# A change to a kernel

A Trainium2 kernel in raw Bass. Each change is traced through the code before it is run; then its result is given, and at the end why.

## The inputs

From the reference program:

~~~python
D_MODEL = 1024
BATCH = 1
SEQ = 1024
DEPTH = 1
DEC_BATCH = 8
DEC_SEQ = 1
PAST_LEN = 4096
PAGE_SIZE = 128
ATTN_WIDTH = D_MODEL // 2
POOL_WIDTH = D_MODEL - ATTN_WIDTH
N_HEADS = 8
HEAD_DIM = ATTN_WIDTH // N_HEADS
POOL_WINDOWS = (2, 4, 8, 16)
N_POOL_GROUPS = len(POOL_WINDOWS)
POOL_GROUP_DIM = POOL_WIDTH // N_POOL_GROUPS
POOL_STATE_LEN = max(POOL_WINDOWS) - 1
D_FF = -(-8 * D_MODEL // 768) * 256
IN_COLS = 3 * ATTN_WIDTH + N_HEADS + POOL_WIDTH
QBLOCK = 128
DEEPNORM_ALPHA = (2.0 * DEPTH) ** 0.25
DEEPNORM_BETA = (8.0 * DEPTH) ** -0.25
LN_EPS = 1e-5
NEG_INF = -1e30
kernel_name = "hymba_fox_poolformer_deepnorm_step"
~~~

The reference program's inputs, by name, type and shape:

~~~text
x_prompt: float32 [1, 1024, 1024]
x_sample: float32 [8, 1, 1024]
cache_k: float32 [1, 320, 128, 8, 64]
cache_v: float32 [1, 320, 128, 8, 64]
cache_logf: float32 [1, 320, 128, 8]
state_pool: float32 [1, 8, 15, 512]
page_table: int32 [8, 32]
w_in: float32 [1, 1024, 2056]
b_f: float32 [1, 8]
w_pool: float32 [1, 4, 128, 128]
pool_scale: float32 [1, 512]
w_o: float32 [1, 1024, 1024]
ln1_g: float32 [1, 1024]
ln1_b: float32 [1, 1024]
w_gate: float32 [1, 1024, 2816]
w_up: float32 [1, 1024, 2816]
w_down: float32 [1, 2816, 1024]
ln2_g: float32 [1, 1024]
ln2_b: float32 [1, 1024]
~~~

## The kernel

This version passes the check below. Parts that the changes do not touch are left out, as marked.

~~~python
from contextlib import ExitStack
import numpy as np
import concourse.bass as bass
from concourse import mybir
F32 = mybir.dt.float32
F32R = mybir.dt.float32r
I32 = mybir.dt.int32
U32 = mybir.dt.uint32
ALU = mybir.AluOpType
ACT = mybir.ActivationFunctionType
AX = mybir.AxisListType
P = 128
D = 1024
KC = D // P
ROWS = 1024
RT = ROWS // P
NB = 8
H = 8
HD = 64
AW = H * HD
PAIRS = H // 2
STEPS = 2 * RT
# ... lines 23 to 25 left out
CH = 4
NCH = NPAGE // CH
KP = 2
NKP = NPAGE // KP
KS = 3
KE = 4
NE = 2
EARLY = NE * NKP
POOL_PAGES = 320
DFF = 2816
FT = DFF // P
SCALE = HD ** -0.5
# ... lines 38 to 42 left out
WS = 3
# ... lines 44 to 49 left out
TILES = list(range(3 * PAIRS)) + [3 * PAIRS + g for g in reversed(range(GROUPS))]
CATORDER = (0, 1, 2, 7, 6, 5, 3, 4)
SLOTS = PAIRS * STEPS
def product_steps():
    share = [RT + 4 - s % RT for s in range(STEPS) for _ in range(2)]
    chunks, last = {}, {}
    for p in range(PAIRS):
        positions = range(3 * p + 3, 3 * p + 6) if p + 1 < PAIRS else range(3 * PAIRS, NWT)
        steps = [(n, m, k) for n in positions for m in range(3) for k in range(KC)]
        at = 0
        for c in range(2 * STEPS):
# ... lines 61 to 64 left out
            at = to
# ... lines 66 to 116 left out
def parts(kind, g):
# ... lines 118 to 145 left out
        self.eng, self.sem, self.n = eng, sem, 0
# ... lines 147 to 150 left out
def numbered(names):
    return {name: n for n, name in enumerate(names)}
def build(nc, t):
    ctx = ExitStack()
    with ctx:
        def sb(name, shape, dt=F32):
            return ctx.enter_context(nc.sbuf_tensor(name, shape, dt))
        def sem(name):
            return ctx.enter_context(nc.semaphore(name))
        XH = sb("XH", [P, KC, XW], F32R)
        XL = sb("XL", [P, KC, XW], F32R)
        WR = sb("WR", [P, WS, D])
        WH = sb("WH", [P, WS, D], F32R)
# ... lines 164 to 169 stand in the diff
        causalR = sb("causalR", [P, P], F32R)
        blkmask = sb("blkmask_sb", [P, H])
# ... lines 172 to 184 left out
        CS = sb("CS", [P, KC, NB])
        LNEW = sb("LNEW", [NB, NB, H])
# ... lines 187 to 193 stand in the diff
        dg = sb("dg", [H, H])
        rden = sb("rden", [P, 1])
# ... lines 196 to 205 left out
        PSM = ctx.enter_context(nc.psum_tensor("PSM", [P, 8, HALF], F32))
# ... lines 207 to 210 left out
        S = PSM[:, 0:2, :].rearrange("p a n -> p (a n)")
# ... lines 212 to 217 left out
        def output_weights(m):
# ... lines 219 to 221 left out
            else:
                part = (WH, WL) if m in (0, 3) else (R2, R2)
                at = 2 * (m in (1, 4))
# ... lines 225 to 238 left out
        TB = PSM[:, 4:6, :].rearrange("p a n -> p (a n)")
        OB = PSM[:, 6, :]
        B7 = PSM[:, 7, :]
        causal = GB[:].rearrange("p t h -> p (t h)")[:, 0:P]
        sc = SC[:].rearrange("p t h -> p (t h)")
        xs_raw, wf_raw = sc[:, 2 * KC * NB:3 * KC * NB], sc[:, 3 * KC * NB:]
# ... lines 245 to 256 stand in the diff
        fz, fa, fb, fnf = (AR[0:H, n * 1040:n * 1040 + FRW] for n in range(4))
# ... lines 258 to 264 stand in the diff
        EARLY_SCORES = [PR[:], PDN[:].rearrange("p a q n -> p (a q n)").rearrange("p (t h) -> p t h", h=H)]
        WIN_AT = (8 * D + 8, 9 * D + 16)
        SN = AR[0:NB, 2 * D:2 * D + NWT * P]
        UN = WR[0:STATE, 2, AW:D]
        PROD = WR[32:32 + NB, 2, AW:D]
        XR = AR[:, 4 * D:8 * D].rearrange("p (i n) -> p i n", i=HRT)
        WP = QB[:].rearrange("p (g n) -> p g n", g=GROUPS)
        STT = WR[0:NB * STATE, 2, 0:AW]
# ... lines 273 to 275 left out
        SS = gb[:, 96:128].rearrange("p (g n) -> p g n", g=GROUPS)
        SD = gb[:, 128:160].rearrange("p (g n) -> p g n", g=GROUPS)
# ... lines 278 to 283 stand in the diff
            return dst[:, m * TH:min((m + 1) * TH, ROWS)]
        KR = [AR[:, n * D:(n + 1) * D] for n in range(KS)]
        LATE_SCORES = AR[:, KS * D:(KS + 1) * D].rearrange("p (b t h) -> p b t h", b=4, t=NPAGE)
        def scores_of(b):
            return SC[:] if b < NE or b == NE + 4 else LATE_SCORES[:, (b - NE) % 5 % 4]
        VR = [AR[:, n * 2 * D:(n + 1) * 2 * D] for n in (2, 3)]
        LG, LB = AR[:, 8 * D:9 * D], AR[:, 9 * D:10 * D]
        GU = AR[:, 8 * D:9 * D]
        AM = AR[:, 9 * D:9 * D + AW]
        VS = AR[:, 9 * D + AW:10 * D]
# ... lines 294 to 296 left out
        xs1, xs2 = AR[0:NB, 6 * D:7 * D], AR[0:NB, 7 * D:8 * D]
        svec = AR[0:NB, 9 * D:10 * D]
# ... lines 299 to 302 left out
        def slots():
            return [(x, *divmod(x, STEPS)) for x in range(SLOTS + 2)]
        order, torder = ["F"], ["F", ("kn", 0)]
        for x, p, s in slots():
# ... lines 307 to 319 stand in the diff
        def raw_slot(e):
            return e % WS if e < KC + 2 * WS else 0
# ... lines 322 to 331 left out
        tb_full, tb_free = sem("tb_full"), sem("tb_free")
        ob_full, ob_free = sem("ob_full"), sem("ob_free")
        dve_chain, pool_chain = sem("dve_chain"), sem("pool_chain")
        f_z, f_t, f_u, f_l, f_done = (sem("f_" + n) for n in ("z", "t", "u", "l", "done"))
        negF_st, g_st, misc_st = sem("negF_st"), sem("g_st"), sem("misc_st")
        nf_ld = [sem("nf_ld0"), sem("nf_ld1")]
# ... lines 338 to 343 stand in the diff
        cat_hi, cat_lo = sem("cat_hi"), sem("cat_lo")
        wo_ld, wo_hi, wo_lo = sem("wo_ld"), sem("wo_hi"), sem("wo_lo")
# ... lines 346 to 353 left out
        ke_ld = [sem(f"ke_ld{n}") for n in range(KE)]
        qw_ld = [sem("qw_ld0"), sem("qw_ld1")]
        qw_used, q_st, sc_st, sc_ld = (sem(n) for n in ("qw_used", "q_st", "sc_st", "sc_ld"))
        v_ld = [sem("v_ld0"), sem("v_ld1")]
        k_mul, k_red, v_used, bank6_zero = sem("k_mul"), sem("k_red"), sem("v_used"), sem("bank6_zero")
# ... lines 359 to 364 left out
        e_ld, e_cs, e_gs, e_g1, e_sum, e_var, e_sd, e_rs, e_x1, e_t, e_xt, e_vec_ld = (
            sem("e_" + n) for n in ("ld", "cs", "gs", "g1", "sum", "var", "sd", "rs", "x1", "t", "xt", "vec_ld"))
# ... lines 367 to 369 left out
        def _(sp):
# ... lines 371 to 379 left out
            for dst, src in ((xs_raw, t["xsT"]), (wf_raw, t["wf"])):
                sp.dma_start(dst, src).then_inc(xswf_ld, 16)
            def entry(e):
# ... lines 383 to 385 left out
                if e == 1 or e > KC:
                    src = t["w_in"][TILES[0 if e == 1 else e - KC]]
                else:
                    src = t["xT"][:, max(0, e - 1), :]
                sp.dma_start(WR[:, raw_slot(e), :], src).then_inc(raw_ld[raw_slot(e)], 16)
            def row_bias(p, hh):
                sp.dma_start(NF[hh], negF_d[2 * p + hh:2 * p + hh + 1, :].to_broadcast([P, ROWS])).then_inc(nf_ld[hh], 16)
            for e in range(WS):
                entry(e)
            for dst, src in ((bfc[:], t["bf"]), (scanmask, t["scanmask"]), (cum, t["cum"]),
                             (ident[:], t["ident"]), (causal, t["causal"]), (psc[:], t["pscale"]),
                             (gumask[:], t["gumask"]), (page[:], t["page"]), (LNEW[:], t["newmask"]), (blkmask[:], t["blkmask"])):
                sp.dma_start(dst, src).then_inc(small_ld, 16)
            def query_weights(p):
                if p == 0:
                    sp.wait_ge(ent_lo, KC + WS + 1)
                elif p == 1:
                    sp.wait_ge(ent_lo, KC + 2 * WS)
                elif p == 2:
                    sp.wait_ge(qw_used, 1)
                else:
                    sp.wait_ge(ob_full, O["q", 0] + 1)
                sp.dma_start(KE_SLOTS[2 + p % 2], t["w_in"][3 * p]).then_inc(qw_ld[p % 2], 16)
            def early_keys(n):
                if n >= KE:
                    pages(n, KE_SLOTS, n % KE, t["cache_k"], ke_ld, k_red, n - KE + 1)
                else:
                    pages(n, KE_SLOTS, n, t["cache_k"], ke_ld)
            def early_scores(b):
                sp.wait_ge(k_red, NKP * (b + 1))
                sp.dma_start(SC_d[b].rearrange("p (t h) -> p t h", h=H), EARLY_SCORES[b % 2]).then_inc(sc_st, 16)
            def queries(b):
                if b >= 1:
                    sp.wait_ge(k_mul, NKP * b)
                sp.dma_start(QB[:], q_d[b:b + 1, :].to_broadcast([P, AW])).then_inc(qb_ld, 16)
# ... lines 421 to 423 left out
            for hh in range(2):
                row_bias(0, hh)
# ... lines 426 to 429 left out
            for dst, src in ((RC, t["rcnt"]), (SEL, t["sel"])):
                sp.dma_start(dst, src).then_inc(mix_ld, 16)
            query_weights(2)
            query_weights(3)
            for x, p, s in slots():
                if x == 6:
                    sp.wait_ge(tb_full, T["g", 1] + 1)
                    early_keys(0)
                    early_keys(1)
                    sp.wait_ge(ob_free, O["q", 1] + 1)
                    sp.dma_start(q_d, QB[0:NB, :]).then_inc(q_st, 16)
                    sp.wait_ge(qw_used, 2)
                    early_keys(2)
                    early_keys(3)
                    sp.wait_ge(q_st, 16)
                    queries(0)
                for n in range(2 * WS + 1, NWT):
                    if ENTRY[n - 1] + 2 == x:
                        entry(KC + n)
# ... lines 449 to 454 left out
                for n in range(KE, EARLY):
                    if ERED[n - KE] == x:
# ... lines 457 to 461 left out
                if x == ERED[-1] + 1:
                    early_scores(NE - 1)
                    sp.wait_ge(k_mul, EARLY)
                    sp.dma_start(WP, t["w_pool"]).then_inc(mix_ld, 16)
            def output_load_raw(m):
                if m >= 1:
                    sp.wait_ge(wo_lo, m)
                sp.dma_start(WR[:, 0:2, :].rearrange("p a n -> p (a n)"), t["w_o4"][OCHUNK[m]]).then_inc(wo_ld, 16)
# ... lines 470 to 474 left out
            def weight_tile(e):
# ... lines 476 to 478 left out
                sp.dma_start(WR[:, raw_weight(e), :], weight_source(kind, f)).then_inc(ffn_ld[raw_weight(e)], 16)
            sp.wait_ge(ent_lo, KC + NWT)
            sp.wait_ge(k_red, EARLY)
            output_load_raw(0)
            sp.dma_start(STT, t["state"]).then_inc(stt_ld, 16)
            output_load_raw(1)
# ... lines 485 to 492 stand in the diff
            sp.wait_ge(sn_st, 16 * 3)
            sp.wait_ge(ob_free, O["sw"] + 1)
            sp.wait_ge(tb_free, T["un"] + 1)
# ... lines 496 to 498 left out
            sp.wait_ge(g_st, 16 * NB)
# ... lines 500 to 503 left out
            sp.dma_start(LG, t["ln1_g"].to_broadcast([P, D])).then_inc(ln1_ld, 16)
            sp.dma_start(LB, t["ln1_b"].to_broadcast([P, D])).then_inc(ln1_ld, 16)
            sp.wait_ge(cat_lo, 2 * KC)
            for i in range(HRT, RT):
                sp.dma_start(ACC[:, i, :], t["x"][i * P:(i + 1) * P, :]).then_inc(x_ld, 16)
# ... lines 509 to 523 left out
            def stream_tile(n):
                if n < 2:
                    sp.wait_ge(k_red, NB * NKP)
# ... lines 527 to 598 left out
        def _(pool):
            link = Chain(pool, pool_chain)
# ... lines 601 to 655 left out
            for g in reversed(range(GROUPS)):
# ... lines 657 to 662 left out
                at = WIN_AT[0]
                link(pool.tensor_copy(AR[:, at:at + 1], u[:, 0:1]))
                ins = pool.tensor_tensor(AR[:, at + 1:at + ROWS], u[:, 1:], u[:, 0:ROWS - 1], ALU.add)
                for n in range(1, g + 1):
                    link(ins)
                    src, dst = WIN_AT[(n + 1) % 2], WIN_AT[n % 2]
# ... lines 669 to 675 left out
            for c, dst in ((1, t["k_s"]), (2, t["v_s"])):
                pool.dma_start(dst.rearrange("b (p n) -> b p n", p=PAIRS), qkv[:, c]).then_inc(sn_st, 16)
            pool.dma_start(t["p_s"][:, STATE - 1, :], SN[:, 3 * PAIRS * P:]).then_inc(sn_st, 16)
            def rest(e):
# ... lines 680 to 682 left out
                pool.tensor_tensor(lo, WR[:, raw_weight(e), :], hi.bitcast(F32), ALU.subtract).then_inc(ffn_lo, 1)
# ... lines 684 to 696 left out
            for i in range(RT - 1):
# ... lines 698 to 700 left out
                pool.tensor_tensor(ACC[:, i, :], ACC[:, i, :], LB2, ALU.add).then_inc(n2_b, 1)
        @block.scalar
        def _(act):
            def entry_hi(e):
                act.wait_ge(raw_ld[raw_slot(e)], raw_count(e))
                if e == 1 or e > KC:
# ... lines 707 to 709 left out
                    dst = WH[:, tile_slot(n), :]
                else:
                    dst = XH[:, max(0, e - 1), 0:ROWS]
                act.copy(dst, WR[:, raw_slot(e), :]).then_inc(ent_hi, 1)
            def keep(n, m):
# ... lines 715 to 717 left out
                elif 3 <= n < 3 * PAIRS:
                    kind, p = n % 3, n // 3
                    if kind == 0:
                        act.wait_ge(conv_lo, 6 * (p - 1) + 4)
                    elif kind == 2:
                        act.wait_ge(tb_full, T["vn", p - 1] + 1)
# ... lines 724 to 737 stand in the diff
                    act.copy(SST[:, TILES[n], :], third(n, m)[:, LASTW:])
                    act.copy(raw_product(n, m), third(n, m)[:, 0:LASTW]).then_inc(pt_free, 1)
            def query_hi(p, hh):
                a = slice(64 * hh, 64 * hh + 64)
                act.wait_ge(pt_free, 9 * p + 3)
                if p >= 1:
                    act.wait_ge(s_full, U["s", STEPS * (p - 1) + RT * hh + RT - 1] + 1)
                act.copy(R2[a, 3 * hh, :], QX[a, :]).then_inc(conv_hi, 1)
            def key_hi(p, hh, n):
                a, b = slice(64 * hh, 64 * hh + 64), slice(64 - 64 * hh, 128 - 64 * hh)
                act.wait_ge(pt_free, 9 * p + 6)
                if p >= 1:
# ... lines 750 to 757 stand in the diff
                act.wait_ge(tb_full, T["kn", p] + 1)
                if p >= 1:
# ... lines 760 to 772 stand in the diff
                    act.wait_ge(pt_full, 3 * (NWT - 1))
                elif m < 3:
                    act.wait_ge(pt_full, 3 * NWT)
                    act.wait_ge(s_full, U["s", SLOTS - 1] + 1)
                else:
                    act.wait_ge(o_full, OINDEX[(HRT - 1, 0) if m == 3 else (RT - 1, 1)] + 1)
                hi = (WH[:, 0:2, :], R2[:, 0:2, :], R2[:, 4:6, :], WH[:, 0:2, :], R2[:, 0:2, :])[m]
# ... lines 780 to 787 stand in the diff
                act.copy(XH[:, k, hc], ACC[:, k, hc]).then_inc(cat_hi, 1)
            act.wait_ge(xswf_ld, 32)
            act.copy(XH[:, :, ROWS:], xs_raw.rearrange("p (k n) -> p k n", k=KC)).then_inc(small_hi, 1)
            act.copy(wfH[:].rearrange("p k n -> p (k n)"), wf_raw).then_inc(small_hi, 1)
# ... lines 792 to 794 left out
            act.copy(identR[:], ident[:]).then_inc(cons_hi, 1)
            act.copy(causalR[:], causal).then_inc(cons_hi, 1)
# ... lines 797 to 816 left out
            for x, p, s in slots():
                if x < SLOTS:
                    w = (x % RT + 1) * P
                    act.wait_ge(s_free, U["s", x] + 1)
# ... lines 821 to 828 stand in the diff
                    key_rows(p + 1)
                if x < SLOTS:
                    for n, m, k in CHUNKS[p, 2 * s]:
# ... lines 832 to 843 stand in the diff
                            keep(n, m)
# ... lines 845 to 853 left out
                for n in range(2 * WS, NWT):
                    if ENTRY[n] == x:
# ... lines 856 to 865 stand in the diff
                cat_rows_hi(1, k)
            output_hi(2)
            def tile_hi(e):
# ... lines 869 to 874 left out
                elif kind == "U" and f >= 1:
# ... lines 876 to 880 left out
                act.copy(weight_slot(kind, f)[0], WR[:, raw_weight(e), :]).then_inc(ffn_hi, 1)
# ... lines 882 to 884 left out
            def rows_hi(v):
                act.wait_ge(tb_full, T["x1", v] + 1)
                act.copy(XH[:, :, v * P:(v + 1) * P], TB.rearrange("p (k n) -> p k n", k=KC)).then_inc(x1_hi, 1)
            def rows_alpha(v):
                act.wait_ge(x1_hi, v + 1)
                act.mul(ACC[:, v, :], ACC[:, v, :], ALPHA).then_inc(n1_alpha, 1)
# ... lines 891 to 907 left out
            def hidden_hi(f):
                act.wait_ge(gu_done, f + 1)
                act.copy(R2[:, 2 * (f % 2), :], GU).then_inc(hh_done, 1)
# ... lines 911 to 983 left out
        def _(pe):
# ... lines 985 to 988 left out
            def claim_tb(n):
                if n >= 1:
                    pe.wait_ge(tb_free, n)
                return TB
            def claim_ob(n):
                if n >= 1:
                    pe.wait_ge(ob_free, n)
                return OB
# ... lines 997 to 1012 left out
            def turn(src, n=RT):
                for i in range(n):
                    ins = pe.transpose(TB[:, i * P:(i + 1) * P], src(i), ident[:])
                return ins
# ... lines 1017 to 1019 left out
            for k in range(KC):
                pe.wait_ge(ent_lo, x_entered(k))
                for m in range(3):
# ... lines 1023 to 1025 left out
                    if k == KC - 1 and m >= 1:
                        ins.then_inc((s_full, tb_full)[m - 1], 1)
# ... lines 1028 to 1032 left out
            ob = claim_ob(O["ft"])
            for i in range(RT):
                pe.transpose(ob[:, i * H:(i + 1) * H], fz[:, i * P:(i + 1) * P], ident[0:H, 0:H])
            pe.transpose(ob[0:NB, RT * H:(RT + 1) * H], fz[:, ROWS:FRW], ident[0:H, 0:H]).then_inc(ob_full, 1)
# ... lines 1037 to 1039 left out
            turn(lambda i: KX[0][:, i * P:(i + 1) * P]).then_inc(tb_full, 1)
            pe.wait_ge(cons_hi, 2)
            def scores(x, p, s):
                hh, i = s // RT, s % RT
                if i == 0:
                    pe.wait_ge(conv_hi, 6 * p + 3 * hh + 3)
                    pe.wait_ge(conv_lo, 6 * p + 3 * hh + 3)
                ps, w = claim(U["s", x]), (i + 1) * P
                for c in range(0, w, HALF):
                    n = min(HALF, w - c)
                    diag = c + n == w
                    for part in (1, 2):
                        ins = pe.matmul(ps[:, c:c + n], R2[:, 3 * hh, i * P:(i + 1) * P],
                                        R2[:, 3 * hh + part, c:c + n], start=(part == 1),
                                        stop=(part == 2 and not diag))
                    if diag:
# ... lines 1056 to 1075 stand in the diff
                pe.wait_ge(mix_ld, 16 * 3)
                for half in range(2):
                    hc = slice(half * HALF, (half + 1) * HALF)
                    ins = pe.matmul(ps[:, hc], WP[:, g, :], AR[:, at + half * HALF:at + (half + 1) * HALF],
                                    start=True, stop=True)
                ins.then_inc(s_full, 1)
            def sample_queries(m):
                ob = claim_ob(O["q", m])
                for p in (2 * m, 2 * m + 1):
                    pe.wait_ge(qw_ld[p % 2], 16 * (p // 2 + 1))
                    for k in range(KC):
                        ins = pe.matmul(ob[0:NB, (p % 2) * P:(p % 2 + 1) * P], xs_raw[:, k * NB:(k + 1) * NB],
                                        KE_SLOTS[2 + p % 2][:, k * P:(k + 1) * P], start=(k == 0), stop=(k == KC - 1))
                    ins.then_inc(ob_full if p % 2 else qw_used, 1)
# ... lines 1090 to 1095 stand in the diff
                    pe.wait_ge(suf_scan, 2)
                    ob = claim_ob(O["c"])
                    for m in range(2):
                        ins = pe.matmul(ob[:, m * H:(m + 1) * H], cum, suftot[:, m, :], start=True, stop=True)
                    ins.then_inc(ob_full, 1)
                if x in (4, 5):
                    pe.wait_ge(ob_free, O["c"] + 1)
                    claim_tb(T["g", x - 4])
                    turn(lambda h: LS[:, x - 4, h * P:(h + 1) * P]).then_inc(tb_full, 1)
                if s == 1 and p < PAIRS:
# ... lines 1106 to 1113 stand in the diff
                    turn(lambda i: KX[(p + 1) % 2][:, i * P:(i + 1) * P]).then_inc(tb_full, 1)
                if x < SLOTS:
                    for n, m, k in CHUNKS[p, 2 * s]:
                        product_step(n, m, k)
# ... lines 1118 to 1123 stand in the diff
                    mixer(MIXSLOT[x])
# ... lines 1125 to 1139 stand in the diff
            pe.wait_ge(stt_ld, 16)
            for g in range(GROUPS):
                ins = pe.matmul(ob[:, g * NB:(g + 1) * NB], STT[:, g * P:(g + 1) * P], SEL[:, g, :], start=True, stop=True)
            ins.then_inc(ob_full, 1)
            claim_tb(T["un"])
            pe.wait_ge(u_tail, GROUPS)
            for g in range(GROUPS):
                ins = pe.transpose(TB[0:STATE, g * P:(g + 1) * P], UT[:, g, 0:STATE], ident[:])
            ins.then_inc(tb_full, 1)
            mixer(0)
            def sample_mixer():
                ob = claim_ob(O["sw"])
# ... lines 1152 to 1154 left out
                ins.then_inc(ob_full, 1)
            def rows_turn(v):
                claim_tb(T["x1", v])
                pe.wait_ge(n1_b, v + 1)
                turn(lambda k: ACC[:, v, k * P:(k + 1) * P]).then_inc(tb_full, 1)
            def maximum(b):
                pe.wait_ge(m_max, b + 1)
                pe.transpose(PSM[0:H, 6, 0:P], mxp[:], ident[:]).then_inc(m_t, 1)
# ... lines 1163 to 1352 left out
        def _(dve):
            link = Chain(dve, dve_chain)
# ... lines 1355 to 1387 left out
            def mixer_input(g):
                at = window(g)
# ... lines 1390 to 1413 left out
            def keep_sample(m):
                dve.wait_ge(tb_full, T["sn", m] + 1)
                dve.tensor_copy(SN[:, m * D:(m + 1) * D], TB[0:NB, :]).then_inc(tb_free, 1)
            dve.wait_ge(small_hi, 2)
            dve.tensor_tensor(XL[:, :, ROWS:], xs_raw.rearrange("p (k n) -> p k n", k=KC), XH[:, :, ROWS:].bitcast(F32),
                              ALU.subtract).then_inc(small_lo, 1)
            dve.tensor_tensor(wfL[:].rearrange("p k n -> p (k n)"), wf_raw,
                              wfH[:].rearrange("p k n -> p (k n)").bitcast(F32), ALU.subtract).then_inc(small_lo, 1)
# ... lines 1422 to 1426 left out
            dve.wait_ge(tb_full, T["F"] + 1)
            for m, bank in enumerate((0, 1, 4)):
                ins = dve.tensor_scalar(fz[:, m * TH:(m + 1) * TH], PSM[0:H, bank, 0:TH], bfc[:], None, ALU.add)
                ins.then_inc(tb_free if m == 2 else s_free if m == 1 else dve_chain, 1)
            link.n += 1
            dve.wait_ge(dve_chain, link.n)
            dve.wait_ge(s_free, 1)
            dve.wait_ge(tb_free, 1)
            dve.scalar_tensor_tensor(out=fa, in0=fz, scalar=-1.0, in1=fz, op0=ALU.mult, op1=ALU.max).then_inc(f_z, 1)
            dve.wait_ge(f_t, 1)
            dve.tensor_scalar(fnf, fb, 1.0, None, ALU.add).then_inc(f_u, 1)
# ... lines 1438 to 1443 left out
            dve.tensor_tensor(fz, fz, fa, ALU.subtract).then_inc(f_done, 1)
            dve.wait_ge(f_done, 1)
            link(dve.tensor_tensor_scan(fnf[:, 0:ROWS], fone, fz[:, 0:ROWS], 0.0, ALU.mult, ALU.subtract))
            dve.tensor_scalar(fnf[:, 0:ROWS], fnf[:, 0:ROWS], 1.0 / SCALE, None, ALU.mult).then_inc(f_done, 1)
            key_lo(0, 0, 0)
            key_lo(0, 0, 1)
            dve.wait_ge(ob_full, O["ft"] + 1)
            dve.wait_ge(small_lo, 2)
            link(dve.tensor_copy(f_rows.rearrange("p i h -> p (i h)"), OB[:, 0:RT * H]))
            dve.tensor_copy(f_new[:], OB[0:NB, RT * H:(RT + 1) * H]).then_inc(ob_free, 1)
            query_lo(0, 1)
            key_lo(0, 1, 0)
# ... lines 1456 to 1461 stand in the diff
                    w = (i + 1) * P
                    dve.wait_ge(s_full, U["s", x] + 1)
                    if i == 0:
                        dve.wait_ge(nf_ld[hh], 16 * (p + 1))
                    if x >= 2:
                        dve.wait_ge(tb_full, T["t", x - 2] + 1)
                    dve.tensor_tensor_reduce(L[x % 2][:, 0:w], S[:, 0:w], NF[hh][:, 0:w], -SCALE, 3e38,
                                             ALU.add, ALU.min, negm[:, x % 2:x % 2 + 1]).then_inc(s_free, 1)
# ... lines 1470 to 1473 left out
                if s == 0 and 1 <= p < PAIRS:
                    query_lo(p, 1)
# ... lines 1476 to 1481 stand in the diff
                if x in (3, 5):
                    m = (x - 3) // 2
                    dve.wait_ge(ob_full, O["q", m] + 1)
                    dve.tensor_copy(QB[0:NB, 2 * m * P:(2 * m + 2) * P], OB[0:NB, 0:2 * P]).then_inc(ob_free, 1)
                if x == 2:
                    dve.wait_ge(suf_scan, 2)
                    dve.wait_ge(ob_full, O["c"] + 1)
                    for m in range(2):
                        ls = LS[:, m, :].rearrange("p (h k) -> p h k", h=H)
                        tot = OB[:, m * H:(m + 1) * H].rearrange("p (h o) -> p h o", o=1).to_broadcast([P, H, P])
                        ins = dve.tensor_tensor(ls, tot, ls, ALU.subtract)
                    ins.then_inc(ob_free, 1)
                if x in (4, 5):
                    m = x - 4
                    dve.wait_ge(tb_full, T["g", m] + 1)
# ... lines 1497 to 1533 stand in the diff
                    dve.tensor_copy(suftot[:, x, :], LS[:, x, :].rearrange("p (h k) -> p h k", h=H)[:, :, P - 1]
# ... lines 1535 to 1537 left out
                if x == SLOTS - 2:
                    output_lo(0)
            def output(n):
# ... lines 1541 to 1543 left out
                dve.scalar_tensor_tensor(out=ACC[:, i, cols], in0=(XR if i < HRT else ACC)[:, i, cols], scalar=ALPHA,
                                         in1=output_bank(n), op0=ALU.mult, op1=ALU.add).then_inc(o_free, 1)
            def statistics(i, rows, src, done):
# ... lines 1547 to 1550 left out
                dve.tensor_scalar(sd[0:rows, i, 1:2], mv[0:rows, i, 1:2], EPS, None, ALU.add).then_inc(done, 1)
            def inverse(i, rows, done):
                link(dve.reciprocal(rs[0:rows, i, 0:1], sd[0:rows, i, 0:1]))
                dve.scalar_tensor_tensor(out=rs[0:rows, i, 1:2], in0=mv[0:rows, i, 0:1], scalar=-1.0,
                                         in1=rs[0:rows, i, 0:1], op0=ALU.mult, op1=ALU.mult).then_inc(done, 1)
            def half_statistics(i, half):
                return dve.bn_stats(st[:, half, :], ACC[:, i, half * HALF:(half + 1) * HALF])
            def row_scale(i):
                link(dve.bn_aggr(mv[:, i, :], st[:].rearrange("p a n -> p (a n)")))
                dve.tensor_scalar(sd[:, i, 1:2], mv[:, i, 1:2], EPS, None, ALU.add).then_inc(n1_var, 1)
# ... lines 1561 to 1564 left out
            def row_shift(i):
                dve.wait_ge(n1_sd, i + 1)
                dve.reciprocal(rs[:, i, 0:1], sd[:, i, 0:1]).then_inc(n1_rs, 1)
                dve.wait_ge(n1_rs, i + 1)
                dve.scalar_tensor_tensor(out=ACC[:, i, :], in0=ACC[:, i, :], scalar=rs[:, i, 0:1], in1=LB,
                                         op0=ALU.mult, op1=ALU.add).then_inc(n1_b, 1)
            def rows_lo(v):
                cols = slice(v * P, (v + 1) * P)
                dve.wait_ge(x1_hi, v + 1)
                dve.tensor_tensor(XL[:, :, cols], TB.rearrange("p (k n) -> p k n", k=KC),
                                  XH[:, :, cols].bitcast(F32), ALU.subtract).then_inc(tb_free, 1)
# ... lines 1576 to 1839 left out
def kernel(x_prompt, x_sample, cache_k, cache_v, cache_logf, state_pool, page_table, w_in, b_f, w_pool, pool_scale,
# ... lines 1841 to 1856 left out
    def sample_stream():
        out = np.zeros((len(STREAM), P, 2 * D), np.float32)
        for n, (kind, g, r) in enumerate(STREAM):
            if kind in "WD":
                m = arr["w_o" if kind == "W" else "w_down"][0]
                first = (2 * g if kind == "W" else 4 * g + 2 * r) * P
                rows = m[first:first + 2 * P]
# ... lines 1864 to 1881 left out
    scanmask = np.ones((P, H, P), np.float32)
# ... lines 1883 to 1891 left out
    ins = {
        "xT": chunked(x.T), "xsT": chunked(xs.T).reshape(P, -1), "x": x, "xs": xs,
        "w_in": tiles(pair_order, P), "wf": chunked(wf).reshape(P, -1), "bf": arr["b_f"].reshape(H, 1),
        "w_pool": arr["w_pool"][0].transpose(1, 0, 2), "pscale": arr["pool_scale"].reshape(GROUPS, P).T,
        "ws": sample_stream(), "w_o4": tiles(arr["w_o"][0], OCW),
        "ffn": np.stack([tiles(arr["w_gate"][0], P), tiles(arr["w_up"][0], P), arr["w_down"][0].reshape(FT, P, D)], axis=1),
# ... lines 1898 to 1922 left out
~~~

## The check

Each version is built for the chip and then run in the instruction-level simulator with its race detector on. The run must end, and the outputs must be finite and agree with the reference within bounds. A version can fail by a data race, a semaphore race, a deadlock, NaN or inf, wrong values, a read of memory that it has not written, or a refusal by the build. The simulator fills memory that was never written with NaN and refuses most reads of bytes that still belong to an earlier tile.

## Change 1, to the kernel above

~~~diff
--- before.py
+++ after.py
@@ -164,6 +164,8 @@
         WL = sb("WL", [P, WS, D], F32R)
         R2 = sb("R2", [P, 6, D], F32R)
         ACC = sb("ACC", [P, RT, D])
+        with nc.sbuf_tensor("SPLIT", [P, 8 * D], F32R) as SPLIT:
+            pass
         AR = sb("AR", [P, 10 * D + 16])
         ident = sb("ident_sb", [P, P])
         identR = sb("identR", [P, P], F32R)
@@ -187,7 +189,7 @@
         lsub = sb("lsub", [NB, H])
         negm = sb("negm", [P, 2])
         rsum = sb("rsum", [P, 2])
-        rinv = sb("rinv", [P, 2])
+        rinv = sb("rinv", [P, RT, 2])
         mxp = sb("mxp", [P, H])
         Mb = sb("Mb", [P, H])
         gm = sb("gm", [H, 1])
@@ -245,12 +247,12 @@
         f_rows = sc[:, 3 * KC * NB:].rearrange("p (i h) -> p i h", h=H)
         PD, PND = PDN[:, 0], PDN[:, 1]
         L = [AR[:, n * D:(n + 1) * D] for n in (0, 1)]
-        PT = [AR[:, n * D:(n + 1) * D] for n in (2, 3)]
+        PT = SPLIT[:, 2 * D:4 * D].rearrange("p (k a n) -> p k a n", k=RT, a=2)
         NF = [AR[:, n * D:(n + 1) * D] for n in (4, 5)]
-        AO = AR[:, 6 * D:7 * D]
+        VHL = SPLIT[:, 6 * D:8 * D].rearrange("p (k h a n) -> p k h a n", k=RT, h=2, a=2)
         VST = AR[:, 8 * D:9 * D]
         KN = AR[:, 9 * D:10 * D]
-        VN = [ACC[:, 5, :], AR[:, 7 * D:8 * D]]
+        VN = ACC[:, 5, :]
         QX = ACC[:, 6, :]
         KX = [ACC[:, 7, :], ACC[:, 4, :]]
         FRW = ROWS + NB
@@ -258,7 +260,7 @@
         fone = AR[0:H, 4160:4160 + ROWS]
         LF, LS = ACC[:, 0:2, :], ACC[:, 2:4, :]
         GT = ACC[:, 0:2, :]
-        scanmask = VN[1]
+        scanmask = ACC[:, 4, :]
         cum = PR[:].rearrange("p t h -> p (t h)")[:, 0:P]
         SST = sc[:, 0:NWT * NB].rearrange("p (j b) -> p j b", b=NB)
         KE_SLOTS = [ACC[:, 2, :], ACC[:, 3, :], WR[:, 2, :], WR[:, 1, :]]
@@ -278,6 +280,7 @@
         UT = gb[:, 160:224].rearrange("p (g n) -> p g n", g=GROUPS)
         def window(g):
             return WIN_AT[g % 2]
+        HOME = [ACC[:, 7, :], ACC[:, 1, :], ACC[:, 7, :], ACC[:, 3, :]]
         def raw_product(n, m):
             kind, p = n % 3, n // 3
             dst = ACC[:, TILES[n] - 3 * PAIRS + GROUPS, :] if n >= 3 * PAIRS else (QX, KX[p % 2], VST)[kind]
@@ -307,13 +310,12 @@
             order += [("s", x)] if x < SLOTS else []
             torder += [("g", x - 4)] if x in (4, 5) else []
             torder += [("vn", p)] if s == 1 and p < PAIRS else []
-            torder += [("ct", p - 1)] if s == 2 and p >= 1 else []
             torder += [("kn", p + 1)] if s == 11 and p + 1 < PAIRS else []
             torder += [("t", x - 1)] if 1 <= x <= SLOTS else []
             order += [("w", MIXSLOT[x])] if x in MIXSLOT else []
         U = numbered(order + [("w", 0)])
-        T = numbered(torder + [("ct", PAIRS - 1), ("sn", 0), ("sn", 1), "un"] + [("x1", i) for i in range(RT)])
-        O = numbered(["ft", "c", ("pv", 0), ("q", 0), ("pv", 1), ("pv", 2), ("q", 1)] + [("pv", x) for x in range(3, SLOTS)]
+        T = numbered(torder + [("sn", 0), ("sn", 1), "un"] + [("x1", i) for i in range(RT)])
+        O = numbered(["ft", ("pv", 0), "c", ("pv", 1), ("q", 0), ("pv", 2), ("pv", 3), ("q", 1)] + [("pv", x) for x in range(4, SLOTS)]
                     + ["sp", "sw"])
         def entered(n):
             return 2 if n == 0 else KC + n + 1
@@ -338,6 +340,7 @@
         idx_ld, logf_ld = sem("idx_ld"), sem("logf_ld")
         suf_scan, conv_hi, conv_lo = sem("suf_scan"), sem("conv_hi"), sem("conv_lo")
         kn_st, vn_st, e_done, inv_done = sem("kn_st"), sem("vn_st"), sem("e_done"), sem("inv_done")
+        pt_hi, vn_hi, vn_kept, home_done = sem("pt_hi"), sem("vn_hi"), sem("vn_kept"), sem("home_done")
         pads, u_win, u_tail, d_done = sem("pads"), sem("u_win"), sem("u_tail"), sem("d_done")
         mix_ld, stt_ld, sn_st = sem("mix_ld"), sem("stt_ld"), sem("sn_st")
         sd_done, lnew_done = sem("sd_done"), sem("lnew_done")
@@ -485,8 +488,7 @@
             sp.wait_ge(s_free, U["s", SLOTS - 1] + 1)
             for i in range(HRT):
                 if i == 2:
-                    sp.wait_ge(tb_full, T["ct", PAIRS - 1] + 1)
-                    sp.wait_ge(vn_st, 16 * PAIRS)
+                    sp.wait_ge(ob_full, O["pv", SLOTS - 1] + 1)
                 sp.dma_start(XR[:, i, :], t["x"][i * P:(i + 1) * P, :]).then_inc(xr_ld, 16)
             sp.wait_ge(ob_full, O["pv", SLOTS - 1] + 1)
             output_load_raw(2)
@@ -724,14 +726,17 @@
                     elif p >= 2:
                         act.wait_ge(conv_lo, 6 * (p - 2) + 6)
                         act.wait_ge(tb_full, T["kn", p - 2] + 1)
+                        if p == 2:
+                            act.wait_ge(home_done, 1)
                 elif n >= 3 * PAIRS:
                     g = TILES[n] - 3 * PAIRS
                     if g == 0:
                         act.wait_ge(tb_full, T["kn", PAIRS - 1] + 1)
                     act.wait_ge(conv_lo, 6 * (PAIRS - 1) + (6 if g == 0 else 4) if g in (0, 2) else 6 * (PAIRS - 1))
+                    if g == 3:
+                        act.wait_ge(home_done, 2)
                     if g == 1:
-                        act.wait_ge(ob_full, O["pv", SLOTS - STEPS - 1] + 1)
-                        act.wait_ge(vn_st, 16 * (PAIRS - 1))
+                        act.wait_ge(vn_st, 16 * PAIRS)
                 if m < 2:
                     act.copy(raw_product(n, m), third(n, m)).then_inc(pt_free, 1)
                 else:
@@ -750,8 +755,11 @@
                     act.wait_ge(s_full, U["s", STEPS * (p - 1) + RT * hh + RT - 1] + 1)
                 act.copy(R2[(a, b)[n], 3 * hh + 1, :], KX[p % 2][a, :]).then_inc(conv_hi, 1)
             def store_rows(kind, p):
-                act.wait_ge(tb_free, T[kind, p] + 1)
-                src, dst, stored = (KN, t["k_p"], kn_st) if kind == "kn" else (VN[p % 2], t["v_p"], vn_st)
+                if kind == "kn":
+                    act.wait_ge(tb_free, T["kn", p] + 1)
+                else:
+                    act.wait_ge(vn_kept, p + 1)
+                src, dst, stored = (KN, t["k_p"], kn_st) if kind == "kn" else (VN, t["v_p"], vn_st)
                 act.dma_start(dst[:, p * P:(p + 1) * P].rearrange("(i q) n -> q i n", q=P),
                               src.rearrange("q (i n) -> q i n", i=RT)).then_inc(stored, 16)
             def key_rows(p):
@@ -760,13 +768,21 @@
                     act.wait_ge(kn_st, 16 * p)
                 act.copy(KN, TB).then_inc(tb_free, 1)
                 store_rows("kn", p)
-            def keep_pair(p):
-                act.wait_ge(tb_full, T["ct", p] + 1)
+            def value_rows(p):
+                act.wait_ge(tb_full, T["vn", p] + 1)
+                if p >= 1:
+                    act.wait_ge(ob_full, O["pv", STEPS * p - 1] + 1)
+                    act.wait_ge(vn_st, 16 * p)
+                act.copy(VHL.rearrange("p k h a n -> p (k h) a n")[:, :, 0, :], TB.rearrange("p (k n) -> p k n", n=HD)
+                         ).then_inc(vn_hi, 1)
+                act.copy(VN, TB).then_inc(vn_kept, 1)
+            def keep_home(p):
+                act.wait_ge(ob_free, O["pv", STEPS * p + STEPS - 1] + 1)
                 if p == 0:
                     act.wait_ge(g_st, 16 * NB)
-                elif p == 2:
+                else:
                     act.wait_ge(k_red, EARLY)
-                act.copy(ACC[:, p, :], TB).then_inc(tb_free, 1)
+                act.copy(ACC[:, p, :], HOME[p]).then_inc(home_done, 1)
             def output_hi(m):
                 act.wait_ge(wo_ld, 16 * (m + 1))
                 if m == 0:
@@ -780,8 +796,10 @@
                 act.copy(hi, WR[:, 0:2, :]).then_inc(wo_hi, 1)
             def cat_rows_hi(half, k):
                 act.wait_ge(pt_full, 3 * NWT)
-                if k < PAIRS:
-                    act.wait_ge(tb_free, T["ct", k] + 1)
+                if k in (0, 2):
+                    act.wait_ge(home_done, k // 2 + 1)
+                elif k < PAIRS:
+                    act.wait_ge(ob_free, O["pv", STEPS * k + STEPS - 1] + 1)
                 else:
                     act.wait_ge(s_free, U["w", k - GROUPS] + 1)
                 hc = slice(half * HALF, (half + 1) * HALF)
@@ -821,8 +839,10 @@
                     act.activation(L[x % 2][:, 0:w], L[x % 2][:, 0:w], ACT.Exp, scale=-1.0,
                                    bias=negm[:, x % 2:x % 2 + 1], accum_out=rsum[:, x % 2:x % 2 + 1]
                                    ).then_inc(e_done, 1)
-                if s == 2 and p >= 1:
-                    keep_pair(p - 1)
+                if s == 1 and p < PAIRS:
+                    value_rows(p)
+                if s == 2 and p in (1, 3):
+                    keep_home(p - 1)
                 if s == 3 and p < PAIRS:
                     store_rows("vn", p)
                 if s == 11 and p + 1 < PAIRS:
@@ -832,12 +852,12 @@
                         if k == KC - 1:
                             keep(n, m)
                 v = x - 1
-                if 0 <= v < SLOTS and v % 2:
-                    w = (v % RT + 1) * P
+                if 0 <= v < SLOTS:
+                    n = v % RT + 1
                     act.wait_ge(tb_full, T["t", v] + 1)
-                    if v >= 2:
-                        act.wait_ge(ob_full, O["pv", v - 2] + 1)
-                    act.copy(PT[1][:, 0:w], TB[:, 0:w]).then_inc(tb_free, 1)
+                    if v >= 1:
+                        act.wait_ge(ob_full, O["pv", v - 1] + 1)
+                    act.copy(PT[:, 0:n, 0, :], TB[:, 0:n * P].rearrange("p (k n) -> p k n", n=P)).then_inc(pt_hi, 1)
                 if x < SLOTS:
                     for n, m, k in CHUNKS[p, 2 * s + 1]:
                         if k == KC - 1:
@@ -856,10 +876,7 @@
                         entry_hi(KC + n)
                 if x == SLOTS - 3:
                     output_hi(0)
-            for k in CATORDER[:3]:
-                cat_rows_hi(0, k)
-            keep_pair(PAIRS - 1)
-            for k in CATORDER[3:]:
+            for k in CATORDER:
                 cat_rows_hi(0, k)
             output_hi(1)
             for k in CATORDER:
@@ -1056,20 +1073,17 @@
                         ins = pe.matmul(ps[:, w - P:w], identR[:], causalR[:], start=False, stop=True)
                 ins.then_inc(s_full, 1)
             def weighted_values(v):
-                p, s = divmod(v, STEPS)
-                hh, i = s // RT, s % RT
-                ob = claim_ob(O["pv", v])
+                p, at = divmod(v, STEPS)
+                hh, i = at // RT, at % RT
+                claim_ob(O["pv", v])
+                pe.wait_ge(inv_done, v + 1)
+                pe.transpose(OB[0:HD, 2 * P:3 * P], rinv[:, i, hh:hh + 1].to_broadcast([P, HD]), ident[:])
                 pe.wait_ge(tb_free, T["t", v] + 1)
                 pe.wait_ge(tb_free, T["vn", p] + 1)
                 for kt in range(i + 1):
-                    ins = pe.matmul(ob[:, 0:HD], PT[v % 2][:, kt * P:(kt + 1) * P],
-                                    VN[p % 2][:, kt * P + hh * HD:kt * P + hh * HD + HD],
-                                    start=(kt == 0), stop=(kt == i))
+                    ins = pe.matmul(OB[:, 0:2 * P], VHL[:, kt, hh].rearrange("p a n -> p (a n)"),
+                                    PT[:, kt].rearrange("p a n -> p (a n)"), start=(kt == 0), stop=(kt == i))
                 ins.then_inc(ob_full, 1)
-            def turn_pair(p):
-                claim_tb(T["ct", p])
-                pe.wait_ge(ob_free, O["pv", STEPS * p + STEPS - 1] + 1)
-                turn(lambda i: AO[:, i * P:(i + 1) * P]).then_inc(tb_full, 1)
             def mixer(g):
                 pe.wait_ge(d_done, GROUPS - g)
                 ps, at = claim(U["w", g]), window(g)
@@ -1090,6 +1104,8 @@
             for x, p, s in slots():
                 if x < SLOTS:
                     scores(x, p, s)
+                if x >= 2:
+                    weighted_values(x - 2)
                 if x in (3, 5):
                     sample_queries((x - 3) // 2)
                 if x == 2:
@@ -1106,8 +1122,6 @@
                     claim_tb(T["vn", p])
                     pe.wait_ge(pt_free, 9 * p + 9)
                     turn(lambda i: VST[:, i * P:(i + 1) * P]).then_inc(tb_full, 1)
-                if s == 2 and p >= 1:
-                    turn_pair(p - 1)
                 if s == 11 and p + 1 < PAIRS:
                     claim_tb(T["kn", p + 1])
                     pe.wait_ge(pt_free, 9 * p + 15)
@@ -1118,6 +1132,8 @@
                 v = x - 1
                 if 0 <= v < SLOTS:
                     claim_tb(T["t", v])
+                    if s == 1 and p < PAIRS:
+                        pe.wait_ge(vn_kept, p + 1)
                     pe.wait_ge(e_done, v + 1)
                     turn(lambda i: L[v % 2][:, i * P:(i + 1) * P], n=v % RT + 1).then_inc(tb_full, 1)
                 if x in MIXSLOT:
@@ -1125,15 +1141,12 @@
                 if x < SLOTS:
                     for n, m, k in CHUNKS[p, 2 * s + 1]:
                         product_step(n, m, k)
-                if x >= 2:
-                    weighted_values(x - 2)
             def turn_sample(m):
                 pe.wait_ge(pt_free, 3 * NWT)
                 claim_tb(T["sn", m])
                 for j in range(8):
                     ins = pe.transpose(TB[0:NB, j * P:(j + 1) * P], SST[:, 8 * m + j, :], ident[:])
                 ins.then_inc(tb_full, 1)
-            turn_pair(PAIRS - 1)
             turn_sample(0)
             turn_sample(1)
             ob = claim_ob(O["sp"])
@@ -1456,6 +1469,22 @@
             key_lo(0, 1, 1)
             for n in range(WS):
                 entry_lo(KC + WS + n)
+            def output_rows(v):
+                q, r = divmod(v, STEPS)
+                hh, i = r // RT, r % RT
+                rows, dims = slice(i * P, (i + 1) * P), slice(64 * hh, 64 * hh + HD)
+                dve.wait_ge(ob_full, O["pv", v] + 1)
+                if q in (0, 2) and r == 0:
+                    dve.wait_ge(conv_lo, 6 * q + 6)
+                    dve.wait_ge(tb_free, T["kn", q] + 1)
+                elif q == 1 and r == 0:
+                    dve.wait_ge(g_st, 16 * NB)
+                elif r == 0:
+                    dve.wait_ge(k_red, EARLY)
+                out = HOME[q][dims, rows]
+                link(dve.tensor_reduce(out, OB[0:HD, 0:2 * P].rearrange("p (a n) -> p n a", a=2), AX.X, ALU.add))
+                link(dve.tensor_tensor(out, out, OB[HD:P, 0:P], ALU.add))
+                dve.tensor_tensor(out, out, OB[0:HD, 2 * P:3 * P], ALU.mult).then_inc(ob_free, 1)
             for x, p, s in slots():
                 if x < SLOTS:
                     hh, i = s // RT, s % RT
@@ -1476,6 +1505,8 @@
                 if s == 1 and 1 <= p < PAIRS:
                     key_lo(p, 1, 0)
                     key_lo(p, 1, 1)
+                if x >= 2:
+                    output_rows(x - 2)
                 for n in range(EARLY):
                     if ERED[n] == x and EMUL.index(EMUL[n]) == n:
                         reduce_keys(n)
@@ -1497,37 +1528,24 @@
                     dve.tensor_copy(GT[:, m, :].rearrange("p (r h) -> p r h", h=H),
                                     TB.rearrange("p (h r) -> p r h", h=H)).then_inc(tb_free, 1)
                 if s == 1 and p < PAIRS:
-                    dve.wait_ge(tb_full, T["vn", p] + 1)
-                    if p >= 2:
-                        dve.wait_ge(vn_st, 16 * (p - 1))
-                    dve.tensor_copy(VN[p % 2], TB).then_inc(tb_free, 1)
+                    dve.wait_ge(vn_hi, p + 1)
+                    parts = VHL.rearrange("p k h a n -> p (k h) a n")
+                    dve.tensor_tensor(parts[:, :, 1, :], TB.rearrange("p (k n) -> p k n", n=HD),
+                                      parts[:, :, 0, :].bitcast(F32), ALU.subtract).then_inc(tb_free, 1)
                 v = x - 1
                 if 0 <= v < SLOTS:
-                    if v % 2 == 0:
-                        w = (v % RT + 1) * P
-                        dve.wait_ge(tb_full, T["t", v] + 1)
-                        if v >= 2:
-                            dve.wait_ge(ob_full, O["pv", v - 2] + 1)
-                        dve.tensor_copy(PT[0][:, 0:w], TB[:, 0:w]).then_inc(tb_free, 1)
+                    q, r = divmod(v, STEPS)
+                    hh, i = r // RT, r % RT
+                    dve.wait_ge(pt_hi, v + 1)
+                    dve.tensor_tensor(PT[:, 0:i + 1, 1, :], TB[:, 0:(i + 1) * P].rearrange("p (k n) -> p k n", n=P),
+                                      PT[:, 0:i + 1, 0, :].bitcast(F32), ALU.subtract).then_inc(tb_free, 1)
                     dve.wait_ge(e_done, v + 1)
-                    if v >= 2:
-                        dve.wait_ge(ob_free, O["pv", v - 2] + 1)
-                    dve.reciprocal(rinv[:, v % 2:v % 2 + 1], rsum[:, v % 2:v % 2 + 1]).then_inc(inv_done, 1)
+                    dve.reciprocal(rinv[:, i, hh:hh + 1], rsum[:, v % 2:v % 2 + 1]).then_inc(inv_done, 1)
                 for n in range(EARLY):
                     if ERED[n] == x and EMUL.index(EMUL[n]) != n:
                         reduce_keys(n)
                 if x in MIXSLOT:
                     mixer_output(MIXSLOT[x])
-                v = x - 2
-                if v >= 0:
-                    q, r = divmod(v, STEPS)
-                    hh, i = r // RT, r % RT
-                    dve.wait_ge(ob_full, O["pv", v] + 1)
-                    dve.wait_ge(inv_done, v + 1)
-                    if r == 0 and q >= 1:
-                        dve.wait_ge(tb_full, T["ct", q - 1] + 1)
-                    dve.tensor_scalar(AO[:, i * P + hh * HD:i * P + hh * HD + HD], OB[:, 0:HD],
-                                      rinv[:, v % 2:v % 2 + 1], None, ALU.mult).then_inc(ob_free, 1)
                 if x < 2:
                     dve.wait_ge(logf_ld, 32)
                     link(dve.tensor_tensor_scan(LS[:, x, :], scanmask, LF[:, x, :], 0.0, ALU.mult, ALU.add))
~~~

### Trace

1. Hunks in order.
- `SPLIT` [P, 8*D] F32R is opened and closed before `AR` [P, 10*D+16], so both start at one address.
- `rinv` becomes [P, RT, 2].
- `PT` = SPLIT 2D..4D, `VHL` = SPLIT 6D..8D, `VN` = ACC 5 only, `AO` is gone.
- `scanmask` moves to ACC 4.
- `HOME` = ACC 7, 1, 7, 3.
- T loses "ct"; O is reordered.
- Four semaphores are added: pt_hi, vn_hi, vn_kept, home_done.
- SP: the XR wait changes.
- ACT: `keep` waits, `store_rows`, `value_rows`, `keep_home`, `cat_rows_hi`, PT high copy.
- PE: `weighted_values` moves earlier and gives a [128, 256] product plus a transpose of a broadcast `rinv`.
- DVE: `output_rows`, low parts of VHL and PT, `rinv`.

2. Space. `SPLIT` is freed before `AR`, so the peak is unchanged; `rinv` grows from 8 to 64 bytes. This assumes the stack allocator gives `AR` the freed address, as the `with` block shows. SPLIT 2D..4D are AR's old PT slots, and 6D..8D are AO and VN[1]. This closes for size.

3. O order against PE issue. At trip x PE now does: scores, weighted_values(x-2), queries at x=3,5, "c" at x=2. x=2: pv0, then c. x=3: pv1, then q0. x=4: pv2. x=5: pv3, then q1. The list reads ft, pv0, c, pv1, q0, pv2, pv3, q1, pv4: a match. DVE at x=2: output_rows(0), then the "c" subtraction. The q copy block at x=3,5 stands after output_rows in the printed loop. It matches.

4. T order. x=1: vn0, then t0. `claim_tb(T["t",0])` waits tb_free n, which the DVE low VHL subtraction raises after vn_hi. VN is copied by ACT after vn_hi, so the PE adds `vn_kept >= p+1` before overwriting TB at s==1. That closes the ACT read. Can ACT and DVE read the two TB banks at once? ACT `act.copy(VN, TB)` runs after vn_hi is raised, and DVE waits only on `vn_hi`, then reads TB. The page on PSUM says two engines on one bank × quadrant at once collide, reads against reads included. Does anything order them? The ACT copy to VN follows the VHL copy directly. DVE waits vn_hi >= p+1 and issues its TB read. No vn_kept wait stands on DVE.

5. Does the passing kernel already have such read pairs? `rows_hi` reads TB on ACT and increments x1_hi, and `rows_lo` waits x1_hi; one ordered pair. In the new PT path, ACT copies, raises pt_hi, then DVE reads: ordered, with ACT's next TB read later. In value_rows the second ACT read has no such order. On x=1, ACT performs VHL high, raises vn_hi, then starts VN from TB; DVE starts the subtraction from the same TB on vn_hi. Both read banks 4 and 5, all four quadrants. Whether the check's race detector treats read against read as a conflict is a separate matter: ordinary race detection needs a write, while the hazard on silicon is a bank collision. The page rule names this overlap as a fault. DVE may be delayed by earlier work at x=1 (the `tensor_tensor_reduce`), but nothing orders it.

6. SPLIT and AR share bytes under two names. Who writes and reads across names? AR regions 2D..4D: `fa, fb` style rows at n*1040 reach up to 3*1040+1032 = 4152, through 2D..4D and just past 4D; `fone` 4160..5184. PT first write is at x=1, v=0, after tb_full t0. f_done chain and "kn",0 transpose precede. DVE's scan reading fone and fz and writing fnf is before e_done through negF. PT first write waits T["t",0], which follows e_done 1, which follows S reduction on DVE after its scan. The negF_st store reads fnf; nf_ld follows it. Closed.

7. VHL at 6D..8D, first write at x=1. The old VN[1] held scanmask at 7D; it moved to ACC 4. Scanmask is read by the scans at x=0,1 (`LS` scan) on DVE. Who else writes ACC 4? KX[1] = ACC 4: `keep(n)` for kind 1, p=1, written by ACT during pair 0's chunks. n=4, m=0: the guard `elif p >= 2` does not cover p=1. What orders scanmask's last read (DVE, x=1) before ACT's KX[1] write? `product_steps` for p=0 runs positions 3..5 over 32 chunks, 216 steps, shares RT+4-s%RT from 12 down. Total share is 2*2*(12+...+5)=272. n=4 starts at step 72 of 216, about share 91; chunks 12,12,11,11,10,10,9,9 sum to 84, so n=4, m=0 ends near step 80, share 100, in chunk 8, s=4. PE's t(1), transposed at x=2, waits e_done 2, and ACT's keep at x=4 comes after its exp x=3, which waits s_free of score 3, a DVE increment issued at x=3, after the DVE scans at x=1. DVE is in order and the scan is linked. Closed.

8. SPLIT 6D.. after pair loop: XR = AR 4D..8D, i=2,3 covers 6D..8D; SP waits ob_full of pv 63, the last VHL read. XR 0,1 are NF. vn_st now concerns ACC 5, and keep g==1 waits 16*PAIRS: ACC slot for g=1 is 5. vn_st 64 requires store_rows("vn",3) at x=51; g=1 lies among the last tiles, 14th position. In pair 3, positions 12..15 are g=3,2,1,0, 288 steps; g=1's first keep, about step 152 of 288, lands past half, s≥6. The store at s==3 precedes. Closed. g=3 writes ACC 7 and waits home_done 2, at x=50, s==2. g=3's m=0 ends at step 8 in chunk 0 of s=0, since share 12 exceeds 8 of 288 scaled (≈12 steps).

9. Test that exactly. Is position 12 g=3? TILES[12..15] = 15,14,13,12, g = 3,2,1,0. raw_product's slot: TILES[n]-12+4 = 7 for g=3. In `keep(12, 0)`, ACT waits home_done >= 2. At x=48 (p=3, s=0), CHUNKS[3,0] has roughly 288*12/272 ≈ 12 steps, including k=7 of (12,0). So ACT blocks at x=48 on home_done 2, raised by keep_home(2), which ACT itself issues at x=50. ACT is a strict FIFO. Unless chunk limits in the omitted lines delay product steps, this hangs. The cumulative `to`, `chunks` and `last` lines are left out. The old guard at the same place says only conv_lo 6*3 for g=3, where conv_lo 18 is reached in pair 2.

10. The same test for p==2: keep(7,0), kind 1, p=2, runs in pair 1's chunks; home_done 1 is raised at x=18, s=2 of pair 1. Positions 6,7,8; n=7 ends its first third at step 80, s≈4, x=20. Fine. For n=6, kind 0 goes to QX, unaffected. So pair 3 alone is exposed. Other guards hint at timing: vn of pair p needs pt_free 9p+9 at s==1, satisfied by the prior pair's tiles. For g=3 nothing printed defers it; yet the shares are proportional, and the `chunks, last` body is unseen, so a special delay cannot be excluded.

11. HOME[2] = ACC 7 for pair 2's outputs: KX[0] is kept for p=2 until conv_lo; output 47 is written at x=49 by DVE. So g=3 into ACC 7 truly must await x=50, and the author placed a wait for it at home_done 2. ACT's trip x=48: keep in `CHUNKS[p, 2*s]` precedes everything of x=50.

12. Operands: the transpose of `rinv` broadcast gives [64,128] at OB columns 256..383. It sets its own start and clears the bank's bits; the matmul then starts its own group, leaving data intact. Output M=128, N=256 fits. DVE inputs with `OB[HD:P]` and HOME dims at 0 or 64 are quadrant aligned; one PSUM input each.

13. Forecast. The self-wait in step 9 is met on every schedule if the proportional chunks place (12, 0) before x=50, and the printed shares say they do. The read pair of step 4 is possible earlier, at x=1, but on two reads. The hang by home_done ranks first, with the TB read pair as the alternative.

Verdict before the run: it deadlocks (chance of passing: 22 in 100).

### Result

The version failed with a data race.

~~~text
PsumBankConflict: PSUM bank conflict (core 0): DVE READ(PSM) and the earlier Activation READ(PSM) both use PSUM bank 4, partitions 0-31, and nothing orders them: the earlier instruction is Activation instruction #44 and engine DVE is only synchronized with Activation instructions through #43.
Prior Instruction I-8422 : ACT TensorCopy out=[dt.float32@ACC_set+5120:[[8192, 128], [1, 1024]]] in=[dt.float32@PSM_set+2048:[[4096, 128], [1, 1024]]]  update:S[vn_kept]++1
Current Instruction I-17615 : DVE TensorTensor wait:S[vn_hi]>=1 out=[dt.float32r@SPLIT_set+6208:[[8192, 128], [128, 16], [1, 64]]] in=[dt.float32@PSM_set+2048:[[4096, 128], [1, 1024]], dt.float32@SPLIT_set+6144:[[8192, 128], [128, 16], [1, 64]]] op=AluOpType.subtract  update:S[tb_free]++1
~~~

## Trying a fix

Steps 4 and 5 found it: Activation #44 is the VN copy raising vn_kept; DVE waits only for vn_hi, raised by #43. DVE needs vn_kept too. Step 9's self-wait on home_done 2 likely follows, so pair 3's products before x=50 are held back without changing later shares.

~~~diff
--- before.py
+++ after.py
@@ -57,4 +57,6 @@
         positions = range(3 * p + 3, 3 * p + 6) if p + 1 < PAIRS else range(3 * PAIRS, NWT)
         steps = [(n, m, k) for n in positions for m in range(3) for k in range(KC)]
+        if p + 1 == PAIRS:
+            share[:5] = [0] * 4 + [sum(share[:5])]
         at = 0
         for c in range(2 * STEPS):
@@ -1530,4 +1532,5 @@
                 if s == 1 and p < PAIRS:
                     dve.wait_ge(vn_hi, p + 1)
+                    dve.wait_ge(vn_kept, p + 1)
                     parts = VHL.rearrange("p k h a n -> p (k h) a n")
                     dve.tensor_tensor(parts[:, :, 1, :], TB.rearrange("p (k n) -> p k n", n=HD),
~~~

The added wait orders both Activation reads of TB before the DVE read, and Activation raises vn_kept without needing that DVE instruction. The share edit puts the first keep of position 12 at x=50, after keep_home(2), and leaves cumulative shares unchanged from there. The chunk arithmetic is left out, so this part is only likely right. A k_red wait in output_rows at x=50, or another hidden fault, may still fail. Chance of passing: 58 in 100.

The patched version passed the check.

The run confirms that the added wait removes the read pair. It does not show that the `share` edit was needed: it was not tested alone, and it guesses at the left-out chunk lines. The patch cures the race. It gives up the overlap of DVE's subtraction with the `VN` copy, and packs pair 3's first products into one chunk. PE's `vn_kept` wait is now needless and could go. The patched version was not run on a chip.

## Why change 1 failed

The deciding rule is the bank rule, given by the message and by the Trainium skill's page "PSUM — Partial Sum Buffer": two engines may not be in one bank × quadrant at once, reads against reads included.

The kernel before the change had a single reader here, DVE's `tensor_copy(VN[p % 2], TB)`.

A chip could be harmed: that page measured ScalarE-read with VectorE-read raising `PSUM_COLLISION`, with mostly wrong data for the readers.

The trace in hindsight. Step 4 found the exact pair and step 5 wrote that "nothing orders it", then left open whether the check would object, with "ordinary race detection needs a write". The PSUM rule covers read pairs, and the message shows that the check applies it. Step 13 ranked the possible hang first, although the race stands at `x == 1` and the suspected self-wait at `x == 48`.

Steps 7 to 10 also miscounted. Three positions × 3 × 8 are 72 steps, not 216; pair 3 has 4 × 3 × 8 = 96, not 288. If the chunks are proportional, the first third of position 4 ends near share 121 of 272, so at about `s` = 6, and that of position 12 near share 23, in `CHUNKS[3, 1]` and not in `CHUNKS[3, 0]` as steps 8 and 9 have it, but still in slot 48. The late placements of steps 7, 8 and 10 survive.

The hang of step 9 stays plausible but was not shown: the failing run stopped earlier, and the patched version holds pair 3's products back, so its pass does not tell whether the hang was there.

To carry over. When a change makes two engines read one PSUM tile, check each pair of their reads of one bank × quadrant: something must order the two, and a wait that counts only an earlier read does not cover a later one. Two such reads need an order as much as a write and a read.
